# A change to a kernel

A Trainium2 kernel in Tile. Each change is traced through the code before it is run; then its result is given, and at the end why.

## The inputs

From the reference program:

~~~python
D_MODEL = 1024
BATCH = 1
SEQ = 512
DEPTH = 2
GRID_W = 64
CTX_LEN = 256
NORM_EPS = 1e-6
ROPE_THETA = 10000.0
RET_HEADS = 4
RET_DK = 128
RET_DV = 256
RET_CHUNK = 128
SWA_HEADS = 16
SWA_KV_HEADS = 2
SWA_HD = 64
WINDOW = 128
GA_HEADS = 8
GA_KV_HEADS = 2
GA_HD = 128
Q_BLOCK = 128
N_EXPERTS = 16
N_GROUPS = 4
EXPERTS_PER_GROUP = N_EXPERTS // N_GROUPS
TOP_K = 2
D_EXPERT = 512
MOE_BLOCK = 128
RET_QK = RET_HEADS * RET_DK
RET_V = RET_HEADS * RET_DV
SWA_Q = SWA_HEADS * SWA_HD
SWA_KV = SWA_KV_HEADS * SWA_HD
GA_Q = GA_HEADS * GA_HD
GA_KV = GA_KV_HEADS * GA_HD
SPLITS = (RET_QK, RET_QK, RET_V, RET_V, SWA_Q, SWA_KV, SWA_KV, GA_Q, GA_KV, GA_KV, D_MODEL, D_MODEL, D_MODEL)
D_IN = 2 * RET_QK + 2 * RET_V + SWA_Q + 2 * SWA_KV + GA_Q + 2 * GA_KV + 3 * D_MODEL
kernel_name = 'hybrid_retention_swa_gqa_moe_dit'
_drawn_inputs = setup_inputs
def setup_inputs(seed: int = 0) -> dict:
    key = jax.random.key(seed)
    ks = jax.random.split(key, 24)
    f32 = jnp.float32
    nrm = jax.random.normal
    def w(k, shape, fan_in, scale=1.0):
        return nrm(k, shape, f32) * (scale * fan_in ** -0.5)
    def gain(k, shape):
        return 1.0 + 0.02 * nrm(k, shape, f32)
    decay0 = jnp.log(2.0 ** (5.0 + jnp.arange(RET_HEADS, dtype=f32)) - 1.0)
    return {
        'x': nrm(ks[0], (BATCH, SEQ, D_MODEL), f32),
        'c': nrm(ks[1], (BATCH, D_MODEL), f32),
        'ctx': nrm(ks[2], (BATCH, CTX_LEN, D_MODEL), f32),
        'c_ctx': nrm(ks[3], (D_MODEL,), f32),
        'w_mod': w(ks[4], (DEPTH, D_MODEL, 6 * D_MODEL), D_MODEL, 0.5),
        'b_mod': 0.01 * nrm(ks[5], (DEPTH, 6 * D_MODEL), f32),
        'g_norm1': gain(ks[6], (DEPTH, D_MODEL)),
        'g_norm2': gain(ks[7], (DEPTH, D_MODEL)),
        'w_in': w(ks[8], (DEPTH, D_MODEL, D_IN), D_MODEL),
        'ret_decay_logit': decay0 + 0.1 * nrm(ks[9], (DEPTH, 2, RET_HEADS), f32),
        'swa_sink': 0.5 * nrm(ks[10], (DEPTH, SWA_HEADS), f32),
        'g_qnorm': gain(ks[11], (DEPTH, GA_HD)),
        'g_knorm': gain(ks[12], (DEPTH, GA_HD)),
        'w_br_ret': w(ks[13], (DEPTH, RET_V, D_MODEL), RET_V),
        'w_br_swa': w(ks[14], (DEPTH, SWA_Q, D_MODEL), SWA_Q),
        'w_br_ga': w(ks[15], (DEPTH, GA_Q, D_MODEL), GA_Q),
        'w_out': w(ks[16], (DEPTH, D_MODEL, D_MODEL), D_MODEL),
        'w_router': w(ks[17], (D_MODEL, N_EXPERTS), D_MODEL),
        'b_router': 0.01 * nrm(ks[18], (N_EXPERTS,), f32),
        'w_gate': w(ks[19], (DEPTH, N_EXPERTS, D_MODEL, D_EXPERT), D_MODEL),
        'w_up': w(ks[20], (DEPTH, N_EXPERTS, D_MODEL, D_EXPERT), D_MODEL),
        'w_down': w(ks[21], (DEPTH, N_EXPERTS, D_EXPERT, D_MODEL), D_EXPERT),
        'g_final': gain(ks[22], (D_MODEL,)),
    }
def setup_inputs(seed=0):
    import zlib
    import numpy as np
    out = dict(_drawn_inputs(seed))
    spreads = {}
    factors = {'g_norm1': 2.807, 'swa_sink': 64.0, 'g_qnorm': 5.292, 'g_knorm': 8.0, 'g_final': 7.955}
    for name, (base, spread) in spreads.items():
        noise = np.random.default_rng([zlib.crc32(name.encode()), seed]).standard_normal(out[name].shape)
        drawn = base * np.exp(spread * noise) if base else spread * noise
        out[name] = __import__('jax').numpy.asarray(drawn.astype(out[name].dtype))
    for name, factor in factors.items():
        out[name] = (out[name] * factor).astype(out[name].dtype)
    return out
~~~

## The kernel

This version passes the check below. Parts that the changes do not touch are left out, as marked.

~~~python
import math
from contextlib import ExitStack
import concourse.bass as bass
import concourse.tile as tile
from concourse import mybir
from concourse._compat import with_exitstack
F32 = mybir.dt.float32
F32R = mybir.dt.float32r
BF16 = mybir.dt.bfloat16
I32 = mybir.dt.int32
AF = mybir.ActivationFunctionType
OP = mybir.AluOpType
AX = mybir.AxisListType
D = 1024
NIMG, NCTX = 4, 2
NE = 16
# ... lines 17 to 21 left out
MW = 12
# ... lines 23 to 26 left out
class Weights:
# ... lines 28 to 31 left out
        self.live = {}
# ... lines 33 to 89 left out
    def pump(self, n=1, ahead=64):
        for _ in range(n):
            if self.made - self.taken >= ahead or not self.make():
                break
    def get(self):
# ... lines 95 to 98 left out
        c = self.chunks.pop(i)
# ... lines 100 to 112 left out
def tile_dit(ctx, tc, a, out):
# ... lines 114 to 127 left out
    def small(shape, dtype, name, bufs=1):
# ... lines 129 to 142 left out
    modd = {l: dram.tile([2, 6, D], F32, name=f"modd{l}") for l in range(2)}
# ... lines 144 to 149 left out
    xa = {l: dram.tile([6, 128, D], F32, name=f"xa{l}") for l in range(2)}
    xb = {0: dram.tile([6, 128, D], F32, name="xb0")}
    h2d = {l: dram.tile([(6 - 2 * l) * 128, D], F32, name=f"h2d{l}") for l in range(2)}
    yd = {l: dram.tile([2 * (6 - 2 * l) * 128, D], F32, name=f"yd{l}") for l in range(2)}
    tabd = {l: dram.tile([768 * NE, 4], I32, name=f"tabd{l}") for l in range(2)}
# ... lines 155 to 161 left out
    def moe_plan(l):
        seq = [("G", 0)]
        for e in range(NE):
            seq.append(("U", e))
            if e + 1 < NE:
                seq.append(("G", e + 1))
            seq.append(("D", e))
# ... lines 169 to 172 left out
    def mod_share(l):
        nm = 6 if l == 0 else 4
        total, slots = 4 * len(mod_blocks(l)), 3 * nm * 2
# ... lines 176 to 186 left out
    for kind, l, b in plan:
        how, ph = "split", 2 * l
        if kind == "br":
# ... lines 190 to 192 left out
            for m in range(6 if l == 0 else 4):
                specs.append((o_src(l, b, m), how, ph))
                for n in range(2):
                    if m == 0:
                        specs += [(a["w_br"][l, b, n][c], how, ph) for c in range(4)]
                    for _ in range(share.pop(0)):
                        specs.append((mod_chunks[l].pop(0), how, ph))
# ... lines 200 to 206 left out
        else:
            what, e = b
            srcs, how, ph = [a[{"G": "w_gate", "U": "w_up", "D": "w_down"}[what]][l, e]], "hold", 2 * l + 1
# ... lines 210 to 271 left out
    wr = small([128, 8, NE], F32, "wr")
    br = small([128, NE], F32, "br")
# ... lines 274 to 291 left out
    def late_consts():
        for t, n in ((c128, "c128"), (s128, "s128"), (c64, "c64"), (s64, "s64"), (wr, "w_router")):
            nc.sync.dma_start(t, a[n])
        nc.sync.dma_start(br, bc(a["b_router"], NE))
# ... lines 296 to 322 left out
    def mod_gen(l, n, pool, tag, w):
        v, half = divmod(n, 2)
        def row(name):
            return pool.tile([2, w], F32, tag=tag, name=f"{name}{l}_{n}")[:, 0:512]
# ... lines 327 to 336 left out
        for c in range(4):
            ch = ws.get()
            wh = ch.h.rearrange("p (k n) -> p k n", k=2)
            wl = ch.l.rearrange("p (k n) -> p k n", k=2)
# ... lines 341 to 345 left out
            ws.free(ch)
# ... lines 347 to 370 left out
    def mod_row(pool, tag, l, j, v, name):
        t = pool.tile([128, D], F32, tag=tag, name=name)
        nc.sync.dma_start(t, bc(modd[l][j, v, :], D))
# ... lines 374 to 379 left out
    def row_rstd(x, scratch):
        ss = small([128, 8], F32, "ss", bufs=4)
        nc.scalar.activation(scratch, x, AF.Square, accum_out=ss[:, 0:1])
        return rstd_of(ss[:, 0:1], D, 1)
# ... lines 384 to 393 left out
    hT = {}
    def eight(t):
        return t.rearrange("p (k t) -> p k t", k=8)
    def dense_block(nm, ms, stat, evac, n=512, cols=None, before=None):
# ... lines 398 to 400 left out
        for i, m in enumerate(ms):
# ... lines 402 to 405 left out
            ps = acc_tile(f"ps{nm}_{m}")
# ... lines 407 to 426 left out
    def wide_block(nm, ms, evac, stat=None, before=None, more=None):
        xc = None if stat else ws.get()
        chunks = []
        for i, m in enumerate(ms):
# ... lines 431 to 438 left out
            for n in range(2):
                ps = acc_tile(f"ps{nm}_{m}{n}")
# ... lines 441 to 462 left out
    def rope(dst, src, nh, hd, m, C, S, hp, shaped=False):
# ... lines 464 to 466 left out
        t2 = hp.tile([128, 512], F32, tag="hp", name="rope2")
# ... lines 468 to 471 left out
        d5 = t2[:, 0:w].rearrange("p (h a s q) -> p h a s q", h=nh, a=2, s=2)
# ... lines 473 to 476 left out
        if shaped:
            v1, v2 = (t[:, 0:w].rearrange("p (h d) -> p h d", h=nh) for t in (t1, t2))
        else:
            v1, v2 = t1[:, 0:w], t2[:, 0:w]
        nc.gpsimd.tensor_tensor(dst, v1, v2, op=OP.add)
    def mixer(l):
# ... lines 483 to 486 left out
        hp = att.enter_context(tc.tile_pool(name=f"hp{l}", bufs=HP))
# ... lines 488 to 494 left out
        def n1_load(m):
# ... lines 496 to 498 left out
            t = [p.tile([128, D], F32, tag="kv" if p is kv else "ot", name=f"n1{l}{m}{i}") for i, p in enumerate(pick)]
# ... lines 500 to 520 left out
        def n1_scale(m):
            if m < 6:
                nc.scalar.activation(pages[m][1], pages[m][0], AF.Copy, scale=rs.pop(m)[:, 0:1])
        def n1_put(m):
            if m >= 6:
                return
            x, t, y = pages.pop(m)
            ps = [oac_tile(f"h1t{l}_{m}{i}") for i in range(2)]
            for k in range(8):
                nc.tensor.transpose(ps[k // 4][:, k % 4 * 128:k % 4 * 128 + 128], t[:, k * 128:(k + 1) * 128], ident)
            hh = pool0.tile([128, D], F32R, tag="pg", name=f"hH{l}_{m}")
            hl = pool0.tile([128, D], F32R, tag="pg", name=f"hL{l}_{m}")
# ... lines 533 to 546 left out
            hT[l, m] = (eight(hh), eight(hl))
# ... lines 548 to 568 left out
        else:
# ... lines 570 to 573 left out
            for n, g in enumerate(gens):
                for _ in g:
# ... lines 576 to 672 left out
        def stat_h(m):
            return hT[l, m]
        def dense_gen():
            for kind, ll, b in mixer_plan(l):
# ... lines 677 to 683 left out
                elif b[0] == "R":
# ... lines 685 to 692 left out
        def pause(n):
            for _ in range(n):
                yield
        class Step:
# ... lines 697 to 704 left out
            def S(self, h):
# ... lines 706 to 710 left out
                nc.vector.reduce_max(st[:, 0, h:h + 1], s[:, 0:self.ns], axis=AX.X)
# ... lines 712 to 751 left out
        def ga_pre(g):
# ... lines 753 to 764 left out
            for m in range(0, 6, 2):
                if m == 0:
                    ld(4)
                tv = tl.pop(m).rearrange("p (m c d) -> p m c d", m=2, c=2)
# ... lines 769 to 806 left out
        def swa_pre():
# ... lines 808 to 819 left out
            for m in range(0, 6, 2):
                if m == 0:
                    ld(4)
                tv = tl.pop(m).rearrange("p (m c) -> p m c", m=2)
# ... lines 824 to 840 left out
        def swa_step(g, qt, quad):
# ... lines 842 to 850 left out
            def prep():
# ... lines 852 to 858 left out
                for x in range(2):
                    lo, hi = x * 64, x * 64 + 64
                    ol, oh = 64 - lo, 128 - lo
                    nc.scalar.copy(qs[lo:hi, :, x, :], pv4[lo:hi])
                    nc.vector.tensor_tensor(qs[ol:oh, :, x, :], pv4[lo:hi], qs[lo:hi, :, x, :].bitcast(F32),
                                            op=OP.subtract)
                qsh[g, qt] = qs
            def score(h, s):
# ... lines 867 to 885 left out
                lastb = {c0 // 512: i for i, (c0, _, _, _) in enumerate(ops)}
# ... lines 887 to 956 left out
        def ret_gen():
            ksc = 128.0 ** -0.5
            tl = {}
            def ld(h, m):
# ... lines 961 to 963 left out
                nc.sync.dma_start(t[:, c0:512], nat[l, f"R{h}"][m, :, c0:512])
# ... lines 965 to 997 left out
            for h in range(4):
                blk = f"R{h}"
# ... lines 1000 to 1015 left out
                for m in range(0, 6, 2):
# ... lines 1017 to 1022 left out
                    for i in range(2):
                        t = tl.pop((h, m + i))
# ... lines 1025 to 1040 left out
                for grp in range(2 if ctx_q else 1):
# ... lines 1042 to 1078 left out
                    if (grp == 1 or not ctx_q) and h < 3:
                        yield from need(*[(f"R{h + 1}", m) for m in range(6)])
# ... lines 1081 to 1100 left out
    def merge(l):
        st = ExitStack()
        bo = st.enter_context(tc.tile_pool(name=f"bo{l}", bufs=PG1))
        rt = st.enter_context(tc.tile_pool(name=f"rt{l}", bufs=1))
        nm = 6 if l == 0 else 4
        ms = list(range(nm))
        ws.set_pools(2 * l, [(raw_p, "raw", RAWB)], [(pool0, "pg", PG0)], [(raw_p, "raw", RAWB)], [])
        def page(name, dtype=F32):
            return bo.tile([128, D], dtype, tag="pg1", name=name)
        y = {m: page(f"y{l}_{m}") for m in ms}
# ... lines 1111 to 1122 left out
        at = [0]
        yT = {}
        def make_yT(m):
            ps = transpose8(y[m], f"yt{l}_{m}")
            hh = pool0.tile([128, D], F32R, tag="pg", name=f"yH{l}_{m}")
            hl = pool0.tile([128, D], F32R, tag="pg", name=f"yL{l}_{m}")
# ... lines 1129 to 1140 left out
        def more():
            for _ in range(share.pop(0)):
                yield next(mods)
        def branch_gen():
            for b in (2, 1, 0):
                def evac(m, n, ps, b=b):
# ... lines 1147 to 1156 left out
                    if n == 1:
                        gates.pop(items[i])
                        at[0] += 1
                def before(i, m, b=b):
                    if b == 2 and i == 1 and l == 0:
                        rows1.append(layer_rows(1))
                    if b == 1 and i == 0:
                        R.prepare()
                    for g in rows1:
                        next(g, None)
                    if b == 0 and i == nm - 1:
# ... lines 1168 to 1171 left out
        R = Router(tc, nc, rt, small, l, nm, tri, ones, br, oac_tile, tabd[l])
# ... lines 1173 to 1179 left out
        def load_x(m):
            if m < nm:
                xo[m] = page(f"xo{l}_{m}")
                nc.sync.dma_start(xo[m], x_src(m))
        def second(m):
            j = 1 if m >= NIMG else 0
            h = page(f"h2_{l}_{m}")
# ... lines 1187 to 1192 left out
            ps = transpose8(h, f"h2t{l}_{m}")
            hf = page(f"h2T{l}_{m}")
# ... lines 1195 to 1197 left out
            lo = oac_tile(f"lg{l}_{m}")
            for k in range(8):
                mm(lo[:, 0:NE], hf[:, k * 128:(k + 1) * 128], wr[:, k, :], k == 0, k == 7)
            yield from R.tile(m, lo)
# ... lines 1202 to 1210 left out
        def before_o(i, m):
# ... lines 1212 to 1220 left out
            if i < nm - 1:
# ... lines 1222 to 1231 left out
        R.finish()
        st.close()
        return R
    def moe(l, R):
        nm = 6 if l == 0 else 4
        T = nm * 128
        st = ExitStack()
        mw = st.enter_context(tc.tile_pool(name=f"mw{l}", bufs=MW))
        mx = st.enter_context(tc.tile_pool(name=f"mx{l}", bufs=2))
        ws.set_pools(2 * l + 1, [(raw_p, "raw", RAWB), (pool0, "pg", PG0)], [(mw, "mw", MW)],
                     [(raw_p, "raw", RAWB)], [(pool0, "pg", RING)])
        def gather(rec, e, t=None):
            if t is None:
                t = mx.tile([128, D], F32, tag="xg", name="xg")
            nc.gpsimd.indirect_dma_start(
                out=t, out_offset=None, in_=h2d[l],
                in_offset=bass.IndirectOffsetOnAxis(ap=rec[:, e, 0:1], axis=0))
            return t
        def x_parts():
            return mx.tile([128, D], F32R, tag="xH", name="xH"), mx.tile([128, D], F32R, tag="xL", name="xL")
        def X(t, to=None, ps=None):
            ps = transpose8(t, "xbt", ps)
            hh, hl = to or x_parts()
            split(hh, hl, ps)
            return eight(hh), eight(hl)
        def up_mm(ps, x, h, lo, k0, first, last):
            WH = h.rearrange("p (k n) -> p k n", k=2)
            WL = lo.rearrange("p (k n) -> p k n", k=2)
            for kk in range(2):
                k = k0 + kk
                mm3(ps, x[0][:, k, :], x[1][:, k, :], WH[:, kk, :], WL[:, kk, :], first and kk == 0, last and kk == 1)
        def hidT_tile():
            return mx.tile([128, 2, 4, 128], F32R, tag="hidT", name="hidT", bufs=1)
        def yo_tile():
            return mx.tile([128, D], F32, tag="yo", name="yo", bufs=1)
        def gs_tile():
            return mx.tile([128, 512], F32, tag="gs", name="gs")
        def hidden_T(hid, hp2=None, tp=None):
            tp = oac_tile("hidt") if tp is None else tp
            for k in range(4):
                nc.tensor.transpose(tp[:, k * 128:(k + 1) * 128], hid[:, k * 128:(k + 1) * 128], ident)
            hp2 = hidT_tile() if hp2 is None else hp2
            split(hp2[:, 0].rearrange("p k t -> p (k t)"), hp2[:, 1].rearrange("p k t -> p (k t)"), tp)
            return hp2
        def down_mm(ps, hT_, h, lo, k):
            for n in range(2):
                c = slice(n * 512, (n + 1) * 512)
                mm3(ps[:, c], hT_[:, 0, k, :], hT_[:, 1, k, :], h[:, c], lo[:, c], k == 0, k == 3)
        gt2row = None
        if l == 1:
            gt2row = mx.tile([128, D], F32, tag="gt2", name="gt2row", bufs=1)
            nc.sync.dma_start(gt2row, bc(modd[1][0, 5, :], D))
        def finish_block(ps, rec, e, yo=None):
            yo = yo_tile() if yo is None else yo
            w = rec[:, e, 2:3].bitcast(F32)
            if l == 0:
                nc.scalar.activation(yo, ps, AF.Copy, scale=w)
            else:
                nc.vector.scalar_tensor_tensor(yo, ps, w, gt2row, op0=OP.mult, op1=OP.mult)
            nc.gpsimd.indirect_dma_start(
                out=yd[l], out_offset=bass.IndirectOffsetOnAxis(ap=rec[:, e, 1:2], axis=0),
                in_=yo, in_offset=None, bounds_check=2 * T - 1, oob_is_err=False)
        rec = R.rec[:, 0]
        xg = {0: gather(rec, 0), 1: gather(rec, 1)}
        ws.limit = len(ws.specs)
        ws.load()
        ws.pump(LEAD, LEAD)
        xs = {0: X(xg.pop(0))}
        W = {}
        def chunk(e, what):
            ch = ws.get()
            W.setdefault(e, []).append(ch)
            return ch
        def used(ch, lead=LEAD):
            ws.pump(2, lead)
            ws.free(ch)
        def up_part(e, c, ps):
            ch = chunk(e, c)
            up_mm(ps, xs[e], ch.h, ch.l, 2 * c, c == 0, c == 3)
            used(ch)
        def silu(gp, gs=None):
# ... lines 1313 to 1333 stand in the diff
            for i in range(8):
                up_mm(gu[:, 512 * (i // 4):512 * (i // 4) + 512], x2, *made[i], 2 * (i % 4), i % 4 == 0, i % 4 == 3)
                if i == 3:
                    silu(gu[:, 0:512], t["gs"])
                make()
            nc.vector.tensor_tensor(t["gs"], t["gs"], gu[:, 512:1024], op=OP.mult)
            hidden_T(t["gs"], t["hT"], t["ht"])
            for k in range(4):
                down_mm(t["xy"], t["hT"], *made[8 + k], k)
                make()
            finish_block(t["xy"], rec, e, t["yo"])
        gp = acc_tile("g")
        for c in range(4):
# ... lines 1347 to 1356 stand in the diff
            hid = gs
            nc.vector.tensor_tensor(hid, gs, up, op=OP.mult)
            if e + 1 < NE:
                gp = acc_tile("g")
                up_part(e + 1, 0, gp)
                up_part(e + 1, 1, gp)
            hT_ = hidden_T(hid)
            if e + 1 < NE:
                up_part(e + 1, 2, gp)
                up_part(e + 1, 3, gp)
                gs = silu(gp)
            yp = att_tile("yps")
# ... lines 1369 to 1386 stand in the diff
            xs.pop(e)
        st.close()
    for l in range(2):
        ws.set_pools(2 * l, *mixer_pools)
        mixer(l)
        moe(l, merge(l))
    def page(name):
        return pool0.tile([128, D], F32, tag="pg", name=name)
    gf = page("gf")
    nc.sync.dma_start(gf, bc(a["g_final"], D))
    xt, y0, y1, rs = {}, {}, {}, {}
    for m in range(NIMG):
        xt[m] = page(f"cx{m}")
        nc.sync.dma_start(xt[m], xa[1][m])
    for m in range(NIMG):
        y0[m], y1[m] = page(f"cy{m}"), page(f"cz{m}")
        nc.sync.dma_start(y0[m], yd[1][m * 128:(m + 1) * 128, :])
        nc.sync.dma_start(y1[m], yd[1][512 + m * 128:512 + (m + 1) * 128, :])
    def last(m):
        nc.vector.scalar_tensor_tensor(xt[m], xt[m], rs[m][:, 0:1], gf, op0=OP.mult, op1=OP.mult)
        nc.sync.dma_start(out[0, m * 128:(m + 1) * 128, :], xt[m])
    for m in range(NIMG):
        nc.vector.tensor_tensor(xt[m], xt[m], y0[m], op=OP.add)
        nc.vector.tensor_tensor(xt[m], xt[m], y1[m], op=OP.add)
        rs[m] = row_rstd(xt[m], y0[m])
        if m:
            last(m - 1)
    last(NIMG - 1)
QUANTUM = {0: 2000, 1: 2150}
# ... lines 1416 to 1421 stand in the diff
        self.tri, self.ones, self.br = tri, ones, br
        self.oac_tile, self.tabd = oac_tile, tabd
        self.rec = small([128, 2, NE, 4], I32, "rec")
        self.nblk = small([128, NE], I32, "nblk")
        self.spacer = small([1, 1], F32, "spacer")
        self.scat = []
    def prepare(self):
        nc, nt, rt, l = self.nc, self.nt, self.rt, self.l
        T = nt * 128
        self.recs = rt.tile([128, 6, 2, 4], I32, name=f"recs{l}")
        nc.vector.memset(self.recs, 0)
        nc.gpsimd.iota(self.recs[:, 0:nt, :, 0], pattern=[[128, nt], [0, 2]], base=0, channel_multiplier=1)
        nc.gpsimd.iota(self.recs[:, 0:nt, :, 1], pattern=[[128, nt], [T, 2]], base=0, channel_multiplier=1)
        self.eidx = rt.tile([128, NE], F32, name=f"eidx{l}")
        nc.gpsimd.iota(self.eidx, pattern=[[1, NE]], base=0, channel_multiplier=0,
                       allow_small_or_imprecise_dtypes=True)
        self.before = rt.tile([128, 4, 4], F32, name=f"before{l}")
        nc.gpsimd.iota(self.before, pattern=[[1, 4], [-1, 4]], base=0, channel_multiplier=0,
                       allow_small_or_imprecise_dtypes=True)
        nc.vector.tensor_scalar(self.before, self.before, 0.0, None, op0=OP.is_gt)
        ini = rt.tile([128, 96, 4], I32, name=f"ini{l}")
        nc.vector.memset(ini, 0)
        nc.vector.memset(ini[:, :, 1], BIG)
        nc.sync.dma_start(self.tabd.rearrange("(p r) f -> p r f", p=128), ini)
        self.cum = rt.tile([128, 7, NE], BF16, name=f"cum{l}")
        self.cumf = rt.tile([128, 7, NE], F32, name=f"cumf{l}")
        nc.vector.memset(self.cumf[:, 0, :], 0.0)
        nc.vector.memset(self.cum[:, 0, :], 0.0)
        self.idx = rt.tile([128, 6, 2], I32, name=f"ridx{l}")
    def ranks(self, out, b, ng, n, tmp):
        nc = self.nc
        shape = [128, ng, n, n]
        other = b[:, :, None, :].to_broadcast(shape)
        own = b[:, :, :, None].to_broadcast(shape)
        t0, t1 = tmp
        nc.vector.tensor_tensor(t0, other, own, op=OP.is_equal)
        nc.vector.tensor_tensor(t0, t0, self.before[:, None, :, :].to_broadcast(shape), op=OP.mult)
        nc.vector.tensor_tensor(t1, other, own, op=OP.is_gt)
        nc.vector.tensor_tensor(t0, t0, t1, op=OP.add)
        nc.vector.reduce_sum(out, t0, axis=AX.X)
    def tile(self, m, lo):
        nc, rt, l = self.nc, self.rt, self.l
        tt = nc.vector.tensor_tensor
        stt = nc.vector.scalar_tensor_tensor
        w = rt.tile([128, 16, NE], F32, tag="rw", name=f"rw{l}_{m}", bufs=2)
        s = w[:, 0, :]
        nc.scalar.activation(s, lo[:, 0:NE], AF.Sigmoid)
        b = w[:, 1, :]
        tt(b, s, self.br, op=OP.add)
        b4 = b.rearrange("p (g e) -> p g e", e=4)
        t0 = w[:, 2:6, :].rearrange("p a (b c) -> p a b c", b=4)
        t1 = w[:, 6:10, :].rearrange("p a (b c) -> p a b c", b=4)
        rk = w[:, 10, :].rearrange("p (g e) -> p g e", e=4)
        self.ranks(rk, b4, 4, 4, (t0, t1))
        top = w[:, 11, :].rearrange("p (g e) -> p g e", e=4)
        stt(top, rk, 2.0, b4, op0=OP.is_lt, op1=OP.mult)
        gs = w[:, 12, 0:4]
        nc.vector.reduce_sum(gs, top, axis=AX.X)
        gr = w[:, 12, 4:8]
        self.ranks(gr[:, None, :], gs[:, None, :], 1, 4, (t0[:, 0:1], t1[:, 0:1]))
        sel = w[:, 12, 8:12]
        nc.vector.tensor_scalar(sel, gr, 0.0, None, op0=OP.is_equal)
        sel16 = sel[:, :, None].to_broadcast([128, 4, 4])
        M = w[:, 13:15, :]
        for j in range(2):
            stt(M[:, j, :].rearrange("p (g e) -> p g e", e=4), rk, float(j), sel16, op0=OP.is_equal, op1=OP.mult)
        bb = rt.tile([128, NE], BF16, tag="bb", name=f"bb{l}_{m}", bufs=2)
        tt(bb, M[:, 0, :], M[:, 1, :], op=OP.add)
        tt(self.cumf[:, m + 1, :], self.cumf[:, m, :], bb, op=OP.add)
        nc.vector.tensor_copy(self.cum[:, m + 1, :], self.cumf[:, m + 1, :])
        two = [128, 2, NE]
        tt(w[:, 2:4, :], M, s[:, None, :].to_broadcast(two), op=OP.mult)
        ww = w[:, 15, 0:4]
        nc.vector.reduce_sum(ww[:, 0:2], w[:, 2:4, :], axis=AX.X)
        tt(ww[:, 2:3], ww[:, 0:1], ww[:, 1:2], op=OP.add)
        nc.vector.reciprocal(ww[:, 3:4], ww[:, 2:3])
        wd = self.recs[:, m, :, 2:3].bitcast(F32)
        nc.vector.tensor_scalar(wd[:, :, 0], ww[:, 0:2], ww[:, 3:4], None, op0=OP.mult)
        yield
        ps = self.oac_tile(f"rk{l}_{m}")
        nc.tensor.matmul(ps[:, 0:NE], self.tri, bb, start=True, stop=False)
        nc.tensor.matmul(ps[:, 0:NE], self.ones, self.cum[:, m, :], start=False, stop=True)
        row = w[:, 4, :]
        stt(row, ps[:, 0:NE], float(NE), self.eidx, op0=OP.mult, op1=OP.add)
        tt(w[:, 6:8, :], M, row[:, None, :].to_broadcast(two), op=OP.mult)
        nc.vector.reduce_sum(w[:, 15, 4:6], w[:, 6:8, :], axis=AX.X)
# ... lines 1508 to 1517 left out
    def finish(self):
        nc, nt, rt = self.nc, self.nt, self.rt
        ps = self.oac_tile(f"cnt{self.l}")
        nc.tensor.matmul(ps[:, 0:NE], self.ones, self.cum[:, nt, :], start=True, stop=True)
        w = rt.tile([128, 2, NE], F32, name=f"cw{self.l}")
        nc.vector.memset(w[:, 1, :], 0.0)
        for b in range(nt):
            nc.vector.tensor_scalar(w[:, 0, :], ps[:, 0:NE], float(128 * b), None, op0=OP.is_gt)
            nc.vector.tensor_tensor(w[:, 1, :], w[:, 1, :], w[:, 0, :], op=OP.add)
        nc.vector.tensor_copy(self.nblk, w[:, 1, :])
        for b in range(2):
            nc.sync.dma_start(self.rec[:, b].rearrange("p e f -> p (e f)"),
                              self.tabd.rearrange("(s e) f -> s (e f)", e=NE)[b * 128:b * 128 + 128, :])
# ... lines 1531 to 1546 left out
    at = 0
# ... lines 1548 to 1621 left out
~~~

## The check

Each version is built for the chip and then run in the instruction-level simulator with its race detector on. The run must end, and the outputs must be finite and agree with the reference within bounds. A version can fail by a data race, a semaphore race, a deadlock, NaN or inf, wrong values, a read of memory that it has not written, or a refusal by the build. The simulator fills memory that was never written with NaN and refuses most reads of bytes that still belong to an earlier tile. Tile gives a tile its slot at its first write; tiles of one tag take their slots in the order in which the code first writes them, while other ready work may be reordered; a deadlock over slots is found when the kernel is built.

## Change 1, to the kernel above

~~~diff
--- before.py
+++ after.py
@@ -1313,21 +1313,21 @@
             gs = gs_tile() if gs is None else gs
             nc.scalar.activation(gs, gp, AF.Silu)
             return gs
-        def overflow_tiles():
+        def overflow_tiles(xg2):
             return dict(w=[[mw.tile([128, 1024], F32R, tag="mw", name=f"w2{i}{j}") for j in range(2)]
-                           for i in range(3)],
-                        xg=mx.tile([128, D], F32, tag="xg", name="xg2"), x=x_parts(), gs=gs_tile(), hT=hidT_tile(),
+                           for i in range(MW // 2 - LEAD + AFTER)],
+                        xg=xg2, x=x_parts(), gs=gs_tile(), hT=hidT_tile(),
                         yo=yo_tile(), gu=att_tile("gu2"), xy=att_tile("xy2"), ht=oac_tile("ht2"))
         def overflow(rec, e, We, t):
-            gather(rec, e, t["xg"])
             made = []
+            nw = len(t["w"])
             def make():
                 i = len(made)
                 if i < 12:
-                    h, lo = t["w"][i % 3]
+                    h, lo = t["w"][i % nw]
                     split(h, lo, We[i].raw)
                     made.append((h, lo))
-            for _ in range(3):
+            for _ in range(nw):
                 make()
             x2 = X(t["xg"], t["x"], t["xy"])
             gu = t["gu"]
@@ -1347,10 +1347,14 @@
             up_part(0, c, gp)
         gs = silu(gp)
         for e in range(NE):
+            if e + 1 < NE:
+                xs[e + 1] = X(xg.pop(e + 1))
             if e + 2 < NE:
                 xg[e + 2] = gather(rec, e + 2)
-            if e + 1 < NE:
-                xs[e + 1] = X(xg.pop(e + 1))
+            nb = nc.values_load(R.nblk[0:1, e:e + 1], min_val=0, max_val=nm)
+            xg2 = mx.tile([128, D], F32, tag="xg", name="xg2")
+            with tc.If(nb > 1):
+                gather(R.rec[:, 1], e, xg2)
             up = acc_tile("u")
             for c in range(4):
                 up_part(e, c, up)
@@ -1369,18 +1373,18 @@
             for k in range(4):
                 ch = chunk(e, 4 + k)
                 down_mm(yp, hT_, ch.h, ch.l, k)
-                used(ch, LEAD if k < 2 else LEAD - 2)
+                used(ch, LEAD if k < 2 else LEAD - AFTER)
             finish_block(yp, rec, e)
-            nb = nc.values_load(R.nblk[0:1, e:e + 1], min_val=0, max_val=nm)
             We = W.pop(e)
             with tc.If(nb > 1):
-                t2 = overflow_tiles()
+                t2 = overflow_tiles(xg2)
                 overflow(R.rec[:, 1], e, We, t2)
                 with tc.If(nb > 2):
                     with tc.For_i(2, nb) as b:
                         rec2 = mx.tile([128, NE, 4], I32, tag="rec2", name="rec2", bufs=1)
                         nc.sync.dma_start(rec2.rearrange("p e f -> p (e f)"),
                                           tabd[l].rearrange("(s e) f -> s (e f)", e=NE)[bass.ds(b * 128, 128), :])
+                        gather(rec2, e, xg2)
                         overflow(rec2, e, We, t2)
             for ch in We:
                 ws.free_raw(ch)
@@ -1416,6 +1420,7 @@
 HP = 13
 LEAD = 5
 FIRST = 14
+AFTER = 3
 class Router:
     def __init__(self, tc, nc, rt, small, l, nt, tri, ones, br, oac_tile, tabd):
         self.tc, self.nc, self.rt, self.l, self.nt = tc, nc, rt, l, nt
~~~

### Trace

1. The diff, hunk by hunk.
   - `overflow_tiles(xg2)`: takes the gathered tile as an argument. The `w` list grows from `range(3)` to `range(MW // 2 - LEAD + AFTER)` pairs in tag `mw`.
   - `overflow`: drops its own gather. The pair index becomes `i % nw`, and the first makes become `range(nw)`.
   - Loop head: X(e+1) now precedes gather(e+2). `nb` is loaded here, and `xg2` (tag `xg`) is gathered inside a first `tc.If(nb > 1)`.
   - Down loop: the late pump threshold changes from `LEAD - 2` to `LEAD - AFTER`.
   - Second If: passes `xg2`. The `For_i` body gathers into it from `rec2`.
   - `AFTER = 3` is added.

2. Tag `xg`, `bufs=2`. Can the earlier xg2 find a slot?
   - Before the loop, xg0 takes slot A and xg1 slot B; `X(xg.pop(0))` is the last reader of A.
   - Trip e=0: X(xg1) ends B's use, gather of tile 2 takes A, and xg2 takes B.
   - Trip e=1: trip 0's second If, which comes earlier in the code, ends B's use, and X reads A; the gather of tile 3 and the new xg2 take these two slots.
   - Trip e=14: the guard `e + 2 < NE` fails, so only xg2 is written. At e=15 only xg2 is written again.
   - At most two are live at once. The X-before-gather swap is what frees B in time, so this tag closes.

3. Who writes xg2 before `X(t["xg"], ...)` reads it?
   - For block 1, the first If writes it under `nb > 1`, and the reader stands under the same `nb`.
   - For blocks 2 and up, `gather(rec2, e, xg2)` writes it in each `For_i` trip before `overflow`.
   - `R.rec[:, 1]` and `R.nblk` are filled in `finish()`, which runs before `moe`. An empty record has index 0 from `ini`, a legal row.
   - GpSimd gathers into SBUF, and Tile orders the tile accesses. No fault here.

4. Tags `xH` and `xL`, two slots each. xs[e] is last read by `up_part(e, c, up)`, before the second If. `x_parts()` in `overflow_tiles` takes its slot while xs[e+1] holds the other. The next trip's X takes it back after the If. This is unchanged by the moved X.

5. Pair count and indexing. `MW // 2 - LEAD + AFTER` = 6 − 5 + 3 = 4 pairs, so 8 tiles.
   - In `overflow`, `range(4)` makes chunks 0 to 3. The up loop then uses chunk i and makes chunk i+4 into pair i % 4, just read. At i=7 chunk 11 is made.
   - The down loop uses chunks 8 to 11, and its `make()` calls do nothing once i reaches 12. Each overwrite follows its pair's last read, so the values are right.
   - All four pairs are first written at the start of the If, and all stay in use through the last down matmuls.

6. Are there 8 free slots in `mw`, which has `bufs=MW` = 12? The prefetched chunks use the same tag: `[(mw, "mw", MW)]`, an h and an lo each.
   - `used` pumps up to `lead` chunks beyond those taken, then frees the current one.
   - In `pump` the guard is `self.made - self.taken >= ahead`; it stops making, but never drops a chunk already made.
   - The lines of `get` that count `taken` are left out. `made - taken` with `ahead=LEAD` gives a peak of 5 ahead plus the one in hand, 6 pairs = 12 tiles = MW, which fits counting at `get`.

7. The down loop by hand, with 5 ahead on entry.
   - k=0: get leaves 4, and pump(2, 5) makes one, so 5.
   - k=1: get leaves 4, pump makes one, so 5, since `LEAD if k < 2` still applies.
   - k=2: get leaves 4. The threshold is now 5 − 3 = 2; 4 >= 2 makes none.
   - k=3: get leaves 3; 3 >= 2 makes none. The loop ends with 3 ahead.
   - Under the old threshold 3: k=2 leaves 4 (none made) and k=3 leaves 3 (none made). The loop also ends with 3.
   - So lowering the threshold changes nothing: two gets from 5 can reach only 3, while the formula for `w` assumes `LEAD - AFTER` = 2.

8. Slots at the second If.
   - Before: 3 chunks ahead × 2 + 3 pairs × 2 = 12 at most, which fits MW.
   - After: 3 × 2 + 4 × 2 = 14 against 12.
   - Who holds the 6 tiles? By `moe_plan`, U(e+1) follows D(e), so they are the first three chunks of U(e+1). They are read by `up_part(e, c, up)` of the next trip, after the second If in the code.
   - The first three pairs take the 6 remaining slots. The fourth pair's h and lo need slots that only the next trip's up matmuls release, and those stand behind the If, a discrete unit that later instructions cannot enter.
   - Could one of the four pairs be released earlier? No: each is written again by chunks i+4 and i+8 and read in the down loop.
   - Trip e=15 has nothing ahead and would fit; e=0 already does not. The If body is traced at build whatever `nb` is, so data does not matter.

9. Could `make()` have returned false earlier, leaving fewer ahead? Its body and RAWB are left out. The old count of at most 12 fits full prefetch. Counting `taken` at the free instead would leave 2, and 12 would fit, but the peak would then use only 10 of the 12 slots.

10. Other places. PSUM tiles gu2, xy2 and ht2 are unchanged. `split` reads `We[i].raw`, freed only after the If by `free_raw`. The extra If adds control flow but no new tile beyond xg2.

11. Weighing: the `xg` reordering and early gather close. The `mw` count does not: 14 tiles are needed with 12 slots, and the release lies behind the waiter on every schedule. The forecast is a slot deadlock found at build, with the left-out `taken` lines as the remaining doubt.

Verdict before the run: it deadlocks (chance of passing: 10 in 100).

### Result

The version deadlocked.

~~~text
DeadlockException: Deadlock detected!
Tile w200_12942 (needed by I-12941, BassTileConditionalBlock from kernel.py::1379) is waiting for a slot of tag 'mw' of pool 'mw0' (bufs=12); only 5 of that tag's slots are held (by wh200_12897, wh201_12910, wh202_12920, wl200_12898, wl201_12911), but this control-flow block can't start until as many are free as its body uses.
If the tiles on a line above must be live at the same time, raise bufs= for their tag or give some of them another tag.
  line 1624, in kernel: nc, feeds = build(_layout(_np, inputs))
  line 1618, in build: with _tile.TileContext(nc) as tc:
~~~

## Trying a fix

Steps 7 and 8 found it. The five held tiles belong to chunks 200 to 202; `wl202` is not listed, so seven slots are free against eight needed, including `w200`. The pump cutoff must follow `AFTER`: filling only while `k < 4 - AFTER` leaves the two chunks `w` assumes.

~~~diff
--- before.py
+++ after.py
@@ -1374,5 +1374,5 @@
                 ch = chunk(e, 4 + k)
                 down_mm(yp, hT_, ch.h, ch.l, k)
-                used(ch, LEAD if k < 2 else LEAD - AFTER)
+                used(ch, LEAD if k < 4 - AFTER else LEAD - AFTER)
             finish_block(yp, rec, e)
             We = W.pop(e)
~~~

From five ahead, k=0 refills to five; k=1, 2 and 3 then leave four, three and two without making any. Two chunks hold at most four tiles and four pairs need eight, which fits `MW`. The next trip pumps from two back to five within its up matmuls. The `mw` deadlock should go. The early conditional gather into `xg2` has not yet been run, so a second fault may be hidden there. Chance of passing: 82 in 100.

The patched version passed the check.

The run confirms that the `mw` deadlock is gone and that no second fault shows in the early gather. The forecast's counts rest on the left-out `get` and `make`; the pass fits them but does not print them. The patch cures the fault for the check and was not run on a chip. It gives up one prefetched chunk across the block, as `LEAD - AFTER` intended, and keeps the fourth pair. No other printed place needs mending.

## Why change 1 failed

The rule comes from the message: the block "can't start until as many are free as its body uses". So the chunks left ahead and the whole body must fit in `bufs` together, and the listed holders show that their readers, in the next trip, did not get ahead of the block. Before the change, three chunks ahead and three pairs made at most 6 + 6 = 12, which fits `MW`.

On a chip. The build stops while the instructions are being ordered, so no program exists and nothing reaches a chip.

The trace in hindsight. The trace's verdict was right. Steps 7 and 8 decided it. Step 8 is false in "The first three pairs take the 6 remaining slots": the block takes none until all its slots are free, and the message waits on the first pair's first tile. Step 8's count of 6 held tiles is one above the message's list; the block fails either way, and why `wl202` is missing is not shown. Steps 6 and 9 rested on the left-out counting in `get`; the three named chunks settle that three, not two, were ahead. "e=0 already does not" is unsettled, as the message names no trip. Step 2 is false in saying that the X-before-gather swap is what frees B in time: in the old order `X(xg.pop(e + 1))` would still stand before the first write of `xg2`, and the tag would close too.

To carry over. When a change adds to the tiles that a conditional block takes from a tag shared with a prefetch ring, or to those left ahead across the block, run the pump thresholds step by step to get the prefetch actually left, and check that left tiles plus the whole body fit in `bufs`.
